# A change to a kernel

A Trainium2 kernel in raw Bass. Each change is traced through the code before it is run; then its result is given, and at the end why.

## The inputs

From the reference program:

~~~python
D_MODEL = 1024
BATCH = 1
SEQ = 256
DEPTH = 2
RET_HEADS = 4
RET_DK = 128
RET_DV = 128
RET_CHUNK = 128
ROPE_BASE = 10000.0
RET_QK_W = RET_HEADS * RET_DK
RET_V_W = RET_HEADS * RET_DV
POOL_WINDOWS = (2, 4, 8, 16)
POOL_GROUPS = 4
POOL_GROUP_DIM = 128
POOL_W = POOL_GROUPS * POOL_GROUP_DIM
SSM_HEADS = 16
SSM_HEAD_DIM = 64
SSM_INNER = SSM_HEADS * SSM_HEAD_DIM
SSM_GROUPS = 2
SSM_STATE = 128
SSM_CONV = 4
SSM_CHUNK = 128
SSM_XBC = SSM_INNER + 2 * SSM_GROUPS * SSM_STATE
FOX_HEADS = 4
FOX_HEAD_DIM = 128
FOX_BLOCK = 128
FOX_W = FOX_HEADS * FOX_HEAD_DIM
N_BRANCH = 4
D_FF = 2816
N_SUBLAYERS = 3
RMS_EPS = 1e-6
GN_EPS = 1e-5
IN_SIZES = (RET_QK_W, RET_QK_W, RET_V_W, RET_V_W, POOL_W, SSM_INNER, SSM_XBC, SSM_HEADS, FOX_W, FOX_W, FOX_W, FOX_HEADS, N_BRANCH * D_MODEL)
IN_WIDTH = 2 * RET_QK_W + 2 * RET_V_W + POOL_W + SSM_INNER + SSM_XBC + SSM_HEADS + 3 * FOX_W + FOX_HEADS + N_BRANCH * D_MODEL
F32 = jnp.float32
_drawn_inputs = setup_inputs
def setup_inputs(seed: int = 0) -> dict:
    key = jax.random.key(seed)
    ks = jax.random.split(key, 24)
    nrm = jax.random.normal
    L, D = DEPTH, D_MODEL
    dt0 = jnp.exp(jax.random.uniform(ks[15], (L, SSM_HEADS), minval=np.log(1e-3), maxval=np.log(1e-1)))
    return {
        "x": nrm(ks[0], (BATCH, SEQ, D), F32),
        "c": nrm(ks[1], (BATCH, D), F32),
        "w_ada": nrm(ks[2], (L, D, 3 * N_SUBLAYERS * D), F32) * D ** -0.5,
        "b_ada": nrm(ks[3], (L, 3 * N_SUBLAYERS * D), F32) * 0.01,
        "norm_pre": 1.0 + 0.05 * nrm(ks[4], (L, N_SUBLAYERS, D), F32),
        "norm_post": 1.0 + 0.05 * nrm(ks[5], (L, N_SUBLAYERS, D), F32),
        "w_ffn_in": nrm(ks[6], (L, 2, D, 2 * D_FF), F32) * D ** -0.5,
        "w_ffn_out": nrm(ks[7], (L, 2, D_FF, D), F32) * D_FF ** -0.5,
        "w_in": nrm(ks[8], (L, D, IN_WIDTH), F32) * D ** -0.5,
        "b_forget": 2.0 + 0.5 * nrm(ks[9], (L, FOX_HEADS), F32),
        "pool_w": nrm(ks[10], (L, POOL_GROUPS, POOL_GROUP_DIM, POOL_GROUP_DIM), F32) * POOL_GROUP_DIM ** -0.5,
        "pool_scale": 1.0 + 0.1 * nrm(ks[11], (L, POOL_W), F32),
        "conv_w": nrm(ks[12], (L, SSM_CONV, SSM_XBC), F32) * SSM_CONV ** -0.5,
        "conv_b": nrm(ks[13], (L, SSM_XBC), F32) * 0.01,
        "dt_bias": dt0 + jnp.log(-jnp.expm1(-dt0)),
        "a_log": jnp.log(jax.random.uniform(ks[14], (L, SSM_HEADS), minval=1.0, maxval=16.0)),
        "d_skip": 1.0 + 0.1 * nrm(ks[16], (L, SSM_HEADS), F32),
        "ssm_norm": 1.0 + 0.05 * nrm(ks[17], (L, SSM_INNER), F32),
        "w_ret_out": nrm(ks[18], (L, RET_V_W, D), F32) * RET_V_W ** -0.5,
        "w_pool_out": nrm(ks[19], (L, POOL_W, D), F32) * POOL_W ** -0.5,
        "w_ssm_out": nrm(ks[20], (L, SSM_INNER, D), F32) * SSM_INNER ** -0.5,
        "w_fox_out": nrm(ks[21], (L, FOX_W, D), F32) * FOX_W ** -0.5,
        "w_out": nrm(ks[22], (L, D, D), F32) * D ** -0.5,
    }
def setup_inputs(seed=0):
    import zlib
    import numpy as np
    out = dict(_drawn_inputs(seed))
    spreads = {}
    factors = {'conv_b': 8.0, 'd_skip': 3.166, 'ssm_norm': 3.044, 'b_ada': 2.692, 'pool_scale': 2.704}
    for name, (base, spread) in spreads.items():
        noise = np.random.default_rng([zlib.crc32(name.encode()), seed]).standard_normal(out[name].shape)
        drawn = base * np.exp(spread * noise) if base else spread * noise
        out[name] = __import__('jax').numpy.asarray(drawn.astype(out[name].dtype))
    for name, factor in factors.items():
        out[name] = (out[name] * factor).astype(out[name].dtype)
    return out
~~~

## The kernel

This version passes the check below. Parts that the changes do not touch are left out, as marked.

~~~python
from contextlib import ExitStack
import numpy as np
import concourse.bass as bass
from concourse import mybir
F32 = mybir.dt.float32
F32R = mybir.dt.float32r
I32 = mybir.dt.int32
ACT = mybir.ActivationFunctionType
ALU = mybir.AluOpType
AX_X = mybir.AxisListType.X
P = 128
D = 1024
T = 256
TT = T // P
KD = D // P
DEPTH = 2
FF = 2816
KF = FF // P
# ... lines 19 to 21 left out
HALF = 512
# ... lines 23 to 25 left out
SUBS = 3 * DEPTH
UNITS = KF // 2
N_IN = 4 * UNITS
N_FFN = N_IN + KF
# ... lines 30 to 47 left out
N_MIX = WOUT + KD
# ... lines 49 to 53 left out
COUNT = [N_MIX if s % 3 == 1 else N_FFN for s in range(SUBS)]
BASE = [sum(COUNT[:s]) for s in range(SUBS + 1)]
CHUNKS = BASE[SUBS]
def landings(g):
    s = max(i for i in range(SUBS) if BASE[i] <= g)
    return 2 if s % 3 == 1 and g - BASE[s] == at_unit("dtff") else 1
LANDED = [16 * sum(landings(h) for h in range(g % N_RAW, g + 1, N_RAW)) for g in range(CHUNKS)]
def splits_on_pool(g):
    s = max(i for i in range(SUBS) if BASE[i] <= g)
# ... lines 63 to 69 left out
def ada_places(s):
    places = {}
    if s == 0:
        for i in range(ADA_FIRST, 24):
# ... lines 74 to 84 stand in the diff
V_SSMN, V_PSC, V_CB, V_CW, V_B20, V_ALOG, V_DSK = (0, 8, 12, 24, 72, 92, 108)
V_N = 116
def constant_table():
    t = np.zeros((P, K_N), np.float32)
# ... lines 89 to 95 left out
    half = P // 2
# ... lines 97 to 112 left out
class Signal:
    def __init__(self, sem, per):
        self.sem, self.per = sem, per
    def at(self, turn, n):
        return turn * self.per + n
class Order:
    def __init__(self, eng, sem):
        self.eng, self.sem, self.n = eng, sem, 0
# ... lines 121 to 141 left out
def build(nc, x_d, c_d, w_ada, b_ada, norm_pre, norm_post, w_ffn_in, w_ffn_out, w_in, pool_w, w_ret_out, w_pool_out,
          w_ssm_out, w_fox_out, w_out, vecs_d, consts_d, out_d):
    with ExitStack() as ctx:
        ctx.enter_context(nc.allow_non_contiguous_dma(reason="small per-layer vectors"))
        cursor = [(nc.sbuf_base + 63) // 64 * 64]
        def at(name, shape, dt, offset):
            return nc.alloc_sbuf_tensor_at(name, shape, dt, offset=offset)
# ... lines 149 to 153 left out
        def sb(name, shape, dt=F32):
            off = cursor[0]
            cursor[0] += nbytes(shape)
            assert cursor[0] <= nc.sbuf_usable_end, (name, cursor[0])
            return at(name, shape, dt, off), off
        def sem(name):
# ... lines 160 to 167 stand in the diff
        KC, _ = sb("consts", [P, K_N])
        VECS, _ = sb("vectors", [P, DEPTH, V_N])
        ACC, _ = sb("ada_acc", [P, 3 * D])
        SLAB, _ = sb("ada_slab", [P, 2, D])
        AROW, _ = sb("scale_row", [P, D])
        GROW, _ = sb("gate_row", [P, D])
        CS, _ = sb("c_silu", [P, KD])
        ONE, _ = sb("one", [P, 2])
        SY, _ = sb("y_square_sums", [P, 2 * TT])
        SX, _ = sb("x_square_sums", [P, 2 * TT])
        NV, _ = sb("newton_v", [P, 8])
        NT, _ = sb("newton_t", [P, 8])
        NH, _ = sb("newton_nh", [P, TT])
        SV, _ = sb("square_part", [P, TT])
        RT, _ = sb("root", [P, TT])
        EPS, _ = sb("eps", [P, 1])
        DUMMY, _ = sb("dummy", [P, 1])
        DG, _ = sb("rstd_diagonal", [P, TT, P])
        RB, _ = sb("rstd_tok", [P, TT])
        TB, _ = sb("newton_tb", [P, TT])
        RSTD, _ = sb("rstd", [P, 8])
        RSSM, _ = sb("rstd_ssm", [P, TT])
        Z20, _ = sb("z20", [P, 2, 20])
        E20, _ = sb("e20", [P, 2, 20])
        S20, _ = sb("s20", [P, 2, 20])
        Q20, _ = sb("q20", [P, 2, 20])
        R20, _ = sb("r20", [P, 2, 20])
        DTV, _ = sb("dt", [P, 2, 16])
        DA, _ = sb("da", [P, 2, 20])
        AEXP, _ = sb("a_exp", [P, 20])
        ACUM, _ = sb("a_cum", [P, 2, 20])
        MX, _ = sb("fox_max", [P, 2, HEADS])
        SUM, _ = sb("fox_sum", [P, 2, HEADS])
        RIN, _ = sb("fox_rsum", [P, 2, HEADS])
# ... lines 202 to 208 left out
        AH, _ = wk("act_hi", [P, KF, T], F32R)
        AL, _ = wk("act_lo", [P, KF, T], F32R)
        GS, _ = wk("gate_silu", [P, 2, 2, T])
        A32, _ = wk("act_full", [P, 2, 2, T])
        cursor_work[0] = work
        PSLAB, _ = wk("ada_slab_first", [P, ADA_FIRST, D])
        cursor_work[0] = work
        SZ, _ = wk("z_silu", [P, 8, T])
# ... lines 217 to 222 left out
        FV, _ = wk("fox_v", [P, TT, HEADS * P])
# ... lines 224 to 238 left out
        SCF = [at(f"scratch_t{b}", [P, HEADS, T], F32, scr_off + b * HEADS * 384 * 4) for b in range(2)]
        SQS = at("squares_ssd", [P, 8, T], F32, xdt_off)
        CB = at("c_b_products", [P, 2, 384], F32, rk_off)
        PM = at("pool_m", [P, P * HEADS], F32, rq_off)
# ... lines 243 to 248 stand in the diff
            return VECS[:, l, a:a + n]
        ident = con(K_ID, P)
        one = ONE[:, 0:1]
        ones = one.to_broadcast([P, P])
        def part(n):
            return ACC[:, n * D:(n + 1) * D]
# ... lines 255 to 267 left out
        a_ok = Signal(sem("scale_row_ready"), 1)
        g_ps = Signal(sem("gate_row_in_psum"), 1)
        g_ok = Signal(sem("gate_row_ready"), 1)
# ... lines 271 to 275 left out
        yrt_ok = Signal(sem("y_root_ready"), 2)
        xrt_ok = Signal(sem("x_root_ready"), 2)
        part_ok = Signal(sem("square_part_ready"), 4)
        f_ok = Signal(sem("x_scaled_ready"), 2)
# ... lines 280 to 285 stand in the diff
        al_ok = Signal(sem("act_lo_ready"), UNITS)
        fv_ok = Signal(sem("fox_v_ready"), 1)
        fq_ok = Signal(sem("fox_q_ready"), 1)
        fk_ok = Signal(sem("fox_k_ready"), 1)
# ... lines 290 to 375 left out
        def _(sp):
# ... lines 377 to 421 left out
            def bias(t, n, order):
                sp.wait_ge(acc_zero.sem, acc_zero.at(t, order + 1))
                col = (t % 3) * 3 * D + n * D
                sp.dma_start(part(n)[0:1, :], b_ada[t // 3:t // 3 + 1, col:col + D]).then_inc(bias_landed[n].sem, 16)
# ... lines 426 to 453 left out
            steps = [(0, i) for i in range(ADA_FIRST, 24)] + [(t, i) for t in range(1, SUBS) for i in range(24)]
# ... lines 455 to 460 left out
            for s in range(SUBS):
                l = s // 3
                for c in range(COUNT[s]):
                    chunk(BASE[s] + c + N_RAW)
                    if s + 1 < SUBS and c == 3:
                        pre_row(s + 1)
                        bias(s + 1, 1, 0)
                        bias(s + 1, 0, 1)
                    if c == 1:
                        post_row(s)
                    if s == 0 and c in (30, 40, 50):
                        dst, src, sig = small_inputs[(c - 30) // 10]
                        sp.dma_start(dst, src).then_inc(sig, 16)
                    if s + 1 < SUBS and c == (18 if s == 0 else 6):
                        bias(s + 1, 2, 2)
                    if s % 3 == 1 and c == 6:
                        sp.wait_ge(fv_ok.sem, fv_ok.at(l, 1))
                        sp.dma_start(PM[:].rearrange("c (g d) -> c g d", g=HEADS),
                                     pool_w[l].rearrange("g c d -> c g d")).then_inc(pm_ok.sem, 16)
                    for step in asked.get((s, c), ()):
                        slab(*step)
            for tt in range(TT):
                for half in range(2):
                    cs = slice(half * HALF, (half + 1) * HALF)
                    sp.wait_ge(x_ok.sem, x_ok.at(SUBS - 1, 2 * tt + half + 1))
                    sp.dma_start(out_d[0, tt * P:(tt + 1) * P, cs], X[:, tt, cs]).then_inc(stored, 16)
            sp.wait_ge(stored, 32 * TT)
        @block.tensor
        def _(pe):
            mm = pe.matmul
# ... lines 491 to 493 left out
            def tok(tt):
                return slice(tt * P, (tt + 1) * P)
            def ffn_in(s, c):
                g = BASE[s] + c
                u, q = c // 4, c % 4
                if c == 0:
                    pe.wait_ge(hh_ok.sem, hh_ok.at(s, 3))
                    pe.wait_ge(hl_ok.sem, hl_ok.at(s, 1))
# ... lines 502 to 529 stand in the diff
                    out = PS[:, 4 + 2 * tt + half, :]
                    cs = slice(half * HALF, (half + 1) * HALF)
                    mm(out, hi[:, k, tok(tt)], wh[:, cs], start=first, stop=False)
                    mm(out, hi[:, k, tok(tt)], wl[:, cs], start=False, stop=False)
                    ins = mm(out, lo[:, k, tok(tt)], wh[:, cs], start=False, stop=last)
                return ins
            def out_chunks(s, c0, n, hi, lo, before):
                for k in range(n - TAIL):
                    before(k)
                    wh, wl = weights(BASE[s] + c0 + k)
                    for tt in range(TT):
                        ins = rows_out(wh, wl, hi, lo, k, tt, k == 0, False)
                    ins.then_inc(w_used, 1)
                for tt in range(TT):
                    for k in range(n - TAIL, n):
                        if tt == 0:
                            before(k)
                        wh, wl = weights(BASE[s] + c0 + k)
                        ins = rows_out(wh, wl, hi, lo, k, tt, False, k == n - 1)
# ... lines 549 to 552 left out
            def shifts(b, tt, last=False):
# ... lines 554 to 557 left out
                for k in range(KD):
                    ins = mm(PS[:, 2 * tt + k // 4, (k % 4) * P:(k % 4 + 1) * P], part(0)[:, k * P:(k + 1) * P], ones,
# ... lines 560 to 562 left out
            def h_turn(b, tt, first=False):
                pe.wait_ge(f_ok.sem, f_ok.at(b, tt + 1))
                for half in range(2):
                    for k in range(4 * half, 4 * half + 4):
                        ins = mm(PS[:, 2 * tt + half, (k % 4) * P:(k % 4 + 1) * P], Y[:, tt, k * P:(k + 1) * P], DG[:, tt, :],
# ... lines 568 to 570 left out
            def scale_sums(t, bank):
                pe.wait_ge(ada_used.sem, ada_used.at(t, 8))
                for half in range(2):
                    cs = slice(half * HALF, (half + 1) * HALF)
                    ins = mm(PS[:, bank + half, :], ones, part(1)[:, cs], start=True, stop=True)
                ins.then_inc(a_ps.sem, 1)
            def first_scale_rows():
                pe.wait_ge(bias_landed[1].sem, bias_landed[1].at(0, 16))
                for half in range(2):
                    cs = slice(half * HALF, (half + 1) * HALF)
                    mm(PS[:, 4 + half, :], ones, part(1)[:, cs], start=True, stop=False)
                for k in range(KD):
                    pe.wait_ge(ada_first[k], 16)
                    for half in range(2):
                        cs = slice(half * HALF, (half + 1) * HALF)
# ... lines 586 to 601 stand in the diff
                    shifts(s, 0)
                    h_turn(s, 0)
                    shifts(s, 1)
# ... lines 605 to 622 stand in the diff
            def scores(q, k, h):
                mm(PS[:, 4 + h, 0:T], k[:, h, 0:P], q[:, h, :], start=True, stop=True)
                return mm(PS[:, 4 + h, T:384], k[:, h, P:T], q[:, h, P:T], start=True, stop=True)
            def weighted(v, s, h):
                out = quad(4)[:, h, :]
                mm(out, v[:, 0, h * P:(h + 1) * P], s[:, h, 0:T], start=True, stop=False)
                return mm(out[:, P:T], v[:, 1, h * P:(h + 1) * P], s[:, h, T:384], start=False, stop=True)
            def decay_rows(h, out):
                mm(out[:, 0:P], DA[:, 0, h:h + 1].to_broadcast([P, P]), con(K_T0, P), start=True, stop=True)
                return mm(out[:, P:T], DA[:, 1, h:h + 1].to_broadcast([P, P]), con(K_T1, P), start=True, stop=True)
            def merged_turn(layer, p):
                bank = 4 if p == 0 else 0
                for k in range(4):
                    for tt in range(TT):
                        col = (k % 2) * T + tt * P
                        ins = pe.transpose(PS[:, bank + k // 2, col:col + P],
                                           Y[:, tt, p * HALF + k * P:p * HALF + (k + 1) * P], ident)
                ins.then_inc(mt_ps.sem, 1)
            def mixer_core(layer, c):
                if c == 14:
                    if layer == 0:
                        pe.wait_ge(small_landed, 16 * N_SMALL)
                    pe.wait_ge(g_ok.sem, g_ok.at(3 * layer + 1, 1))
                    pe.wait_ge(da_ok.sem, da_ok.at(layer, 1))
                    mm(PS[:, 4, 0:20], con(K_T0, P), DA[:, 0, :], start=True, stop=True)
                    mm(PS[:, 5, 0:20], con(K_T1, P), DA[:, 1, :], start=True, stop=True).then_inc(acum_ps.sem, 1)
# ... lines 649 to 658 left out
                if c == 28:
                    pe.wait_ge(xdt_ok.sem, xdt_ok.at(layer, 1))
                    pe.wait_ge(xbc_ok.sem, xbc_ok.at(layer, 3))
                    for g in range(2):
                        mm(PS[:, 6 + g, 0:T], XBC[:, 8 + g, 0:P], XBC[:, 10 + g, :], start=True, stop=True)
                        ins = mm(PS[:, 6 + g, T:384], XBC[:, 8 + g, P:T], XBC[:, 10 + g, P:T], start=True, stop=True)
# ... lines 665 to 667 left out
                    for g in range(HEADS):
                        src = PW if g % 2 == 0 else SCF[1]
                        ins = mm(quad(4)[:, g, :], PM[:, g * P:(g + 1) * P], src[:, g, :], start=True, stop=True)
# ... lines 671 to 772 left out
            def token_chunk(g, j, banks, hi, lo, kn, tts, ks, cols=HALF):
                wh, wl = weights(g)
                for kk in ks:
                    k = len(ks) * j + kk
                    cs = slice(kk * cols, (kk + 1) * cols)
# ... lines 778 to 783 left out
            def mixer(s):
# ... lines 785 to 789 left out
                for j in range(4):
# ... lines 791 to 794 left out
                    if j % 2 == 0:
                        pe.wait_ge(hl_ok.sem, hl_ok.at(s, j // 2 + 1))
                    token_chunk(BASE[s] + j, j, 6, HH, HL, KD, (0,), range(2))
                pe.wait_ge(hl_ok.sem, hl_ok.at(s, 4))
                for j in range(4):
                    token_chunk(BASE[s] + j, j, 6, HH, HL, KD, (1,), range(2)).then_inc(w_used, 1)
# ... lines 801 to 804 left out
                for i, (name, col, n, by_token) in enumerate(MIX):
# ... lines 806 to 808 left out
                    for j in range(n):
# ... lines 810 to 812 left out
                        if name == "dtff":
                            token_chunk(g, 0, 2 * pair, HH, HL, KD, (0, 1), range(KD), 20).then_inc(w_used, 1)
# ... lines 815 to 827 left out
                        wh, wl = weights(g)
                        for kk in range(2):
                            k = 2 * j + kk
                            for t in range(4):
                                out = PS[:, 2 * pair + t // 2, (t % 2) * T:(t % 2 + 1) * T]
                                cs = slice(kk * HALF + t * P, kk * HALF + (t + 1) * P)
# ... lines 834 to 862 left out
                out_chunks(s, WOUT, KD, YSH, YSL, before)
# ... lines 864 to 870 left out
            for s in range(SUBS):
# ... lines 872 to 876 left out
        def _(act):
            fn = act.activation
            state = {"next": 0}
            def split_to(g):
                while state["next"] <= min(g, CHUNKS - 1):
# ... lines 882 to 886 left out
                    width = KD * 20 if landings(n) == 2 else D
                    fn(WH[:, n % N_HI, 0:width], RAW[:, n % N_RAW, 0:width], ACT.Copy).then_inc(w_hi, 1)
            def done(g):
                act.wait_ge(w_used, g)
            def y_square(b, tt):
# ... lines 892 to 898 stand in the diff
                    act.wait_ge(ysq_ok.sem, ysq_ok.at(s, 2))
                for half in range(2):
                    if half:
                        act.wait_ge(yg_ok.sem, yg_ok.at(s, 2 * tt + 1))
                    n = 2 * tt + half
                    fn(PS[:, 2 + half, :], PS[:, 4 + n, :], ACT.Square, accum_out=SY[:, n:n + 1]).then_inc(ysq_ok.sem, 1)
                    if half == 0:
                        act.wait_ge(ysq_ok.sem, ysq_ok.at(s, n + 1))
                        fn(SV[:, tt:tt + 1], SY[:, n:n + 1], ACT.Identity, scale=1.0 / D, bias=EPS[:]).then_inc(part_ok.sem, 1)
                act.wait_ge(ysq_ok.sem, ysq_ok.at(s, 2 * tt + 2))
                act.wait_ge(part_ok.sem, parts(s + 1, 0, tt))
                fn(RT[:, tt:tt + 1], SY[:, 2 * tt + 1:2 * tt + 2], ACT.Sqrt, scale=1.0 / D, bias=SV[:, tt:tt + 1])\
                    .then_inc(yrt_ok.sem, 1)
            def x_square(b, tt):
                for half in range(2):
# ... lines 914 to 919 left out
                    cs = slice(half * HALF, (half + 1) * HALF)
                    fn(PS[:, (4 + n) if b else 6 + half, :], X[:, tt, cs], ACT.Square, accum_out=SX[:, n:n + 1])\
                        .then_inc(xsq_ok.sem, 1)
                    if half == 0:
                        act.wait_ge(xsq_ok.sem, xsq_ok.at(b, n + 1))
                        fn(SV[:, tt:tt + 1], SX[:, n:n + 1], ACT.Identity, scale=1.0 / D, bias=EPS[:]).then_inc(part_ok.sem, 1)
                act.wait_ge(xsq_ok.sem, xsq_ok.at(b, 2 * tt + 2))
                act.wait_ge(part_ok.sem, parts(b, 1, tt))
                fn(RT[:, tt:tt + 1], SX[:, 2 * tt + 1:2 * tt + 2], ACT.Sqrt, scale=1.0 / D, bias=SV[:, tt:tt + 1])\
                    .then_inc(xrt_ok.sem, 1)
            def parts(b, which, tt):
                if b == 0:
                    return tt + 1
                return 2 + 4 * (b - 1) + (2 * tt if b < SUBS else tt) + which + 1
            def h_hi(b, tt):
                for half in range(2):
                    act.wait_ge(t_ps.sem, t_ps.at(b, 2 * tt + half + 1))
                    fn(HH[:, 4 * half:4 * half + 4, tt * P:(tt + 1) * P],
                       PS[:, 2 * tt + half, :].rearrange("p (k t) -> p k t", k=4), ACT.Copy).then_inc(hh_ok.sem, 1)
            def boundary(s):
                n, ts = BASE[s + 1], BASE[s + 1] - TAIL
                split_to(ts + N_HI - 1)
                fn(DUMMY[:], one, ACT.Sqrt)
                y_square(s + 1, 0)
                if s + 1 == SUBS:
# ... lines 945 to 950 left out
                h_hi(s + 1, 0)
                x_square(s + 1, 1)
                split_to(ts + N_HI + 2)
                h_hi(s + 1, 1)
            def ffn(s):
                f = 2 * (s // 3) + (s % 3) // 2
# ... lines 957 to 970 stand in the diff
                    split_to(g + 5)
                boundary(s)
            def mixer(s):
                layer = s // 3
                n_gate, n_sz, n_xbc = 0, 0, 0
                for c in range(N_MIX - TAIL):
                    g = BASE[s] + c
                    ended = [i for i, m in enumerate(MIX) if MIX_AT[i] + m[2] == c]
                    if ended:
# ... lines 980 to 983 left out
                        tiles = quad(2 * pair)
                        if name == "fv":
                            done(g)
                            fn(FV[:], PS[:, 6:8, :], ACT.Copy).then_inc(fv_ok.sem, 1)
                        if name in ("pu", "fq", "fk"):
                            done(g)
                            dst, sig = {"pu": (PU, pu_ok), "fq": (FQ, fq_ok), "fk": (FK, fk_ok)}[name]
                            fn(dst[:], tiles, ACT.Copy).then_inc(sig.sem, 1)
                        if name == "rv":
                            done(g)
                            fn(RV[:], both, ACT.Copy).then_inc(rv_ok.sem, 1)
                        if name == "rg":
                            done(g)
                            fn(RG[:], tiles, ACT.Silu).then_inc(rg_ok.sem, 1)
                        if name == "sz":
                            done(g)
                            fn(SZ[:, 4 * n_sz:4 * n_sz + 4, :], tiles, ACT.Silu).then_inc(sz_ok.sem, 1)
                            n_sz += 1
                        if name == "xbc":
                            done(g)
                            for t in range(4):
                                k = 4 * n_xbc + t
                                ins = fn(XBC[:, k, :], tiles[:, t, :], ACT.Identity, scale=vec(layer, V_CW + 36 + k),
# ... lines 1007 to 1009 left out
                        if name in ("rq", "rk"):
                            done(g)
# ... lines 1012 to 1015 left out
                            fn(SWAP[0:64, :, :], PS[64:128, 2 * pair:2 * pair + 2, :].rearrange("p b (h i) -> p (b h) i", h=2),
                               ACT.Copy)
                            fn(SWAP[64:128, :, :], PS[0:64, 2 * pair:2 * pair + 2, :].rearrange("p b (h i) -> p (b h) i", h=2),
                               ACT.Copy).then_inc(swap_ok.sem, 1)
                        if name == "gate":
                            done(g)
# ... lines 1022 to 1027 left out
                            fn(GATE[:], both, ACT.Sigmoid).then_inc(gate_ok.sem, 1)
                            n_gate += 1
                    for n in range(3):
                        if c == 16 + 4 * n:
                            act.wait_ge(conv_ok.sem, conv_ok.at(layer, n + 1))
                            fn(XBC[:, 4 * n:4 * n + 4, :], XBC[:, 4 * n:4 * n + 4, :], ACT.Silu).then_inc(xbc_ok.sem, 1)
                    if c == 6:
# ... lines 1035 to 1037 left out
                        fn(E20[:], E20[:], ACT.Exp, scale=-1.0).then_inc(e_ok.sem, 1)
                        fn(AEXP[:, 0:16], vec(layer, V_ALOG, 16), ACT.Exp).then_inc(aexp_ok.sem, 1)
                    if c == 29:
                        act.wait_ge(cb_ps.sem, cb_ps.at(layer, 1))
                        fn(CB[:], PS[:, 6:8, 0:384], ACT.Copy).then_inc(cb_ok.sem, 1)
                    if c == 30:
                        act.wait_ge(yp32_ok.sem, yp32_ok.at(layer, 1))
                        fn(YPH[:], SCF[0][:], ACT.Copy).then_inc(yph_ok.sem, 1)
                    for q in range(4):
                        if c == 32 + 4 * q:
                            act.wait_ge(seg_ok.sem, seg_ok.at(layer, q + 1))
                            fn(SCR[:, q % 2, :, :], SCR[:, q % 2, :, :], ACT.Exp).then_inc(lm_ok.sem, 1)
                    if c == 55:
                        act.wait_ge(ys_ok.sem, ys_ok.at(layer, 4))
                        fn(SQS[:], SZ[:], ACT.Square).then_inc(ssm_sq.sem, 1)
# ... lines 1053 to 1064 left out
                    if c == 67:
                        act.wait_ge(fpt_ps.sem, fpt_ps.at(layer, 1))
                        fn(SCR[:, 0, :, :], PS[:, 4:8, 0:384], ACT.Copy).then_inc(fpt_ok.sem, 1)
                    if c == 69:
                        act.wait_ge(fo_ps.sem, fo_ps.at(layer, 1))
                        fn(YFH[:], quad(4), ACT.Copy).then_inc(yfh_ok.sem, 1)
                    if c == 76:
                        act.wait_ge(ro_ps.sem, ro_ps.at(layer, 1))
                        fn(SCF[0][:], quad(4), ACT.Copy).then_inc(ro_ok.sem, 1)
                    if c == 82:
                        act.wait_ge(rc_ok.sem, rc_ok.at(layer, 1))
                        fn(SCF[1][:], SCF[0][:], ACT.Square).then_inc(rsq_ok.sem, 1)
                    if c == 90:
                        act.wait_ge(yr32_ok.sem, yr32_ok.at(layer, 1))
                        fn(YRH[:], SCF[0][:], ACT.Copy).then_inc(yrh_ok.sem, 1)
# ... lines 1080 to 1085 left out
            def merged_hi(layer, p):
                act.wait_ge(mt_ps.sem, mt_ps.at(layer, p + 1))
                fn(YSH[:, 4 * p:4 * p + 4, :], quad(4 if p == 0 else 0), ACT.Copy).then_inc(mh_ok.sem, 1)
            act.wait_ge(c_landed, 16)
            fn(CS[:], CS[:], ACT.Silu).then_inc(c_ok, 1)
# ... lines 1091 to 1094 left out
            h_hi(0, 0)
            h_hi(0, 1)
            split_to(4)
            for s in range(SUBS):
# ... lines 1099 to 1103 left out
        def _(dve):
            chain = Order(dve, dve_order)
            state = {"next": 0}
            def split_to(g):
                while state["next"] <= min(g, CHUNKS - 1):
# ... lines 1109 to 1113 left out
                    width = KD * 20 if landings(n) == 2 else D
                    dve.tensor_tensor(WL[:, n % N_RAW, 0:width], RAW[:, n % N_RAW, 0:width], WH[:, n % N_HI, 0:width],
                                      ALU.subtract).then_inc(w_lo, 1)
            def done(g):
                dve.wait_ge(w_used, g)
            def ada_step(t, i):
# ... lines 1120 to 1132 left out
                dve.scalar_tensor_tensor(part(n), slab, CS[:, k:k + 1], part(n), ALU.mult, ALU.add)\
                    .then_inc(ada_used.sem, 1)
            def scale_row(t, bank):
                dve.wait_ge(a_ps.sem, a_ps.at(t, 1))
# ... lines 1137 to 1147 stand in the diff
                chain(dve.tensor_scalar(nh, sums[:, 2 * tt:2 * tt + 1], -0.5 / D, -0.5 * RMS_EPS, ALU.mult, ALU.add))
            def root(tt, sums):
                nh, r, t = NH[:, tt:tt + 1], RB[:, tt:tt + 1], TB[:, tt:tt + 1]
                chain(dve.scalar_tensor_tensor(nh, sums[:, 2 * tt + 1:2 * tt + 2], -0.5 / D, nh, ALU.mult, ALU.add))
                return nh, r, t
            def refined(nh, r, t, tt):
                chain(dve.reciprocal(r, RT[:, tt:tt + 1]))
                chain(dve.scalar_tensor_tensor(t, r, nh, r, ALU.mult, ALU.mult))
                chain(dve.scalar_tensor_tensor(r, t, 1.5, r, ALU.add, ALU.mult))
            def y_gate(b, tt):
                s = b - 1
                if tt == 0:
                    dve.wait_ge(y0_ps.sem, y0_ps.at(s, 1))
                    dve.wait_ge(g_ok.sem, g_ok.at(s, 1))
                else:
                    done(BASE[s + 1])
                for half in (1, 0):
                    if half == 0:
                        dve.wait_ge(ysq_ok.sem, ysq_ok.at(s, 2 * tt + 1))
                    cs = slice(half * HALF, (half + 1) * HALF)
                    dve.tensor_tensor(Y[:, tt, cs], PS[:, 4 + 2 * tt + half, :], GROW[:, cs], ALU.mult).then_inc(yg_ok.sem, 1)
            def x_update(b, tt):
# ... lines 1170 to 1175 left out
                for half in range(2):
                    dve.wait_ge(yg_ok.sem, yg_ok.at(s, 2 * tt + 2 - half))
                    cs = slice(half * HALF, (half + 1) * HALF)
                    dve.scalar_tensor_tensor(X[:, tt, cs], Y[:, tt, cs], RB[:, tt:tt + 1], X[:, tt, cs], ALU.mult, ALU.add)\
                        .then_inc(x_ok.sem, 1)
            def x_scale(b, tt):
                if tt == 0:
                    dve.wait_ge(a_ok.sem, a_ok.at(b, 1))
                if b == 0:
                    dve.wait_ge(x_landed[tt], 16)
                for half in range(2):
                    if b:
                        dve.wait_ge(x_ok.sem, x_ok.at(b - 1, 2 * tt + half + 1))
                    cs = slice(half * HALF, (half + 1) * HALF)
                    dve.tensor_tensor(Y[:, tt, cs], X[:, tt, cs], AROW[:, cs], ALU.mult)
# ... lines 1191 to 1201 left out
            def h_lo(b, tt, halves=(0, 1)):
                for half in halves:
                    n = 2 * tt + half + 1
                    dve.wait_ge(hh_ok.sem, hh_ok.at(b, n))
                    hs = slice(4 * half, 4 * half + 4)
                    ts = slice(tt * P, (tt + 1) * P)
                    dve.tensor_tensor(HL[:, hs, ts], PS[:, 2 * tt + half, :].rearrange("p (k t) -> p k t", k=4),
                                      HH[:, hs, ts], ALU.subtract).then_inc(hl_ok.sem, 1)
            def boundary(s):
# ... lines 1211 to 1214 left out
                if b == SUBS:
# ... lines 1216 to 1224 left out
                if b % 3 == 1:
                    h_lo(b, 0)
# ... lines 1227 to 1230 left out
                else:
# ... lines 1232 to 1234 left out
                    h_lo(b, 0)
                h_lo(b, 1)
            def ffn(s):
                f = 2 * (s // 3) + (s % 3) // 2
                places = ada_places(s)
# ... lines 1240 to 1262 stand in the diff
            def branch(layer, i, n):
                name, col, _, _ = MIX[i]
                done(BASE[3 * layer + 1] + MIX_AT[i] + MIX[i][2])
                dve.wait_ge(gate_ok.sem, gate_ok.at(layer, n + 1))
# ... lines 1267 to 1276 left out
                else:
                    dve.tensor_tensor(GATE[:], GATE[:], src, ALU.mult).then_inc(gmul_ok.sem, 1)
                    if n == 7:
                        dve.wait_ge(gmul_ok.sem, gmul_ok.at(layer, 6))
                        dve.tensor_tensor(out, out, GATE[:], ALU.add).then_inc(last_merged.sem, 1)
# ... lines 1282 to 1285 left out
            def newton(src, v, r, t, scale, eps):
                chain(dve.tensor_scalar(v, src, scale, eps, ALU.mult, ALU.add))
                chain(dve.tensor_scalar(r.bitcast(I32), v.bitcast(I32), -0.5, float(0x5f3759df), ALU.mult, ALU.add))
                for it in range(3):
                    chain(dve.scalar_tensor_tensor(t, r, -0.5, r, ALU.mult, ALU.mult))
                    chain(dve.scalar_tensor_tensor(t, t, 1.0, v, ALU.mult, ALU.mult))
                    ins = dve.scalar_tensor_tensor(r, t, 1.5, r, ALU.add, ALU.mult)
# ... lines 1293 to 1295 left out
            def mixer(s):
# ... lines 1297 to 1299 left out
                for c in range(N_MIX - TAIL):
                    g = BASE[s] + c
                    ended = [i for i, m in enumerate(MIX) if MIX_AT[i] + m[2] == c]
                    if ended:
# ... lines 1304 to 1306 left out
                        tiles = quad(2 * pair)
                        if name in ("xbc", "rq", "rk"):
                            split_to(g + 4)
                        if name == "dtff":
                            done(g)
                            if layer == 0:
                                dve.wait_ge(small_landed, 16 * N_SMALL)
                            chain(dve.tensor_tensor(Z20[:], PS[:, 2:4, 0:20],
                                                    vec(layer, V_B20, 20).unsqueeze(1).to_broadcast([P, 2, 20]), ALU.add))
# ... lines 1316 to 1332 left out
                        if name in ("rq", "rk"):
# ... lines 1334 to 1337 left out
                            dve.tensor_tensor((RK if n else RQ)[:], tiles, cos, ALU.mult).then_inc(rcos_ok.sem, 1)
# ... lines 1339 to 1506 left out
        def _(pool):
# ... lines 1508 to 1515 left out
            def zero(t, n):
                pool.memset(part(n), 0.0).then_inc(acc_zero.sem, 1)
# ... lines 1518 to 1560 left out
            def rotate(layer, n):
# ... lines 1562 to 1565 left out
                pool.tensor_tensor(dst[:], dst[:], SWAP[:], ALU.add).then_inc(rot_ok.sem, 1)
            def squares_summed(layer):
# ... lines 1568 to 1570 left out
                pool.tensor_tensor(SQS[:, 0, :], SQS[:, 0, :], SQS[:, 1, :], ALU.add).then_inc(ssq_ok.sem, 1)
            def merge(layer, n):
                half = slice((n % 2) * HALF, (n % 2 + 1) * HALF)
                pool.wait_ge(gmul_ok.sem, gmul_ok.at(layer, n + 1))
                pool.tensor_tensor(Y[:, :, half], Y[:, :, half], GATE[:], ALU.add).then_inc(merged.sem, 1)
# ... lines 1576 to 1626 left out
~~~

## The check

Each version is built for the chip and then run in the instruction-level simulator with its race detector on. The run must end, and the outputs must be finite and agree with the reference within bounds. A version can fail by a data race, a semaphore race, a deadlock, NaN or inf, wrong values, a read of memory that it has not written, or a refusal by the build. The simulator fills memory that was never written with NaN and refuses most reads of bytes that still belong to an earlier tile.

## Change 1, to the kernel above

~~~diff
--- before.py
+++ after.py
@@ -74,11 +74,11 @@
             places.setdefault(2 + i - ADA_FIRST, []).append((0, i))
     if s + 1 < SUBS:
         for i in range(24):
-            c = int(50 + 2.1 * i) if s % 3 == 1 else int(16 + 1.75 * i) if s == 0 else 10 + 2 * i
+            c = int(50 + 2.1 * i) if s % 3 == 1 else int(16 + 1.8 * i) if s == 0 else int(6 + 2.2 * i)
             places.setdefault(c, []).append((s + 1, i))
     return places
 ADA_AT = {step: (s, c) for s in range(SUBS) for c, steps in ada_places(s).items() for step in steps}
-A_SUM_FFN = 34
+A_SUM_FFN = N_IN + 4
 K_ID, K_NEGT, K_ZERO, K_NEGF, K_T0, K_T1, K_COS, K_SIN, K_FIX, K_MEAN, K_DEC = (
     0, 128, 256, 384, 512, 640, 768, 1024, 1280, 1344, 1472)
 K_N = K_DEC + HEADS * 384
@@ -160,8 +160,7 @@
             return ctx.enter_context(nc.semaphore(name))
         X, _ = sb("x_res", [P, TT, D])
         Y, _ = sb("y_tok", [P, TT, D])
-        HH, _ = sb("h_hi", [P, KD, T], F32R)
-        HL, _ = sb("h_lo", [P, KD, T], F32R)
+        HP, _ = sb("h_hi_lo", [P, KD, 2, T], F32R)
         RAW, raw_off = sb("w_raw", [P, N_RAW, D])
         WL = at("w_lo", [P, N_RAW, D], F32R, raw_off)
         WH, _ = sb("w_hi", [P, N_HI, D], F32R)
@@ -243,6 +242,7 @@
         PS = ctx.enter_context(nc.psum_tensor("ps", [P, 8, HALF], F32))
         def quad(b):
             return PS[:, b:b + 2, :].rearrange("p b (h i) -> p (b h) i", h=2)
+        HH, HL = HP[:, :, 0, :], HP[:, :, 1, :]
         def con(a, n):
             return KC[:, a:a + n]
         def vec(l, a, n=1):
@@ -280,6 +280,10 @@
         t_ps = Signal(sem("h_in_psum"), 4)
         hh_ok = Signal(sem("h_hi_ready"), 4)
         hl_ok = Signal(sem("h_lo_ready"), 4)
+        glo_ok = Signal(sem("gate_lo_half_copied"), UNITS)
+        ulo_ok = Signal(sem("up_lo_half_copied"), UNITS)
+        gsum_ok = Signal(sem("gate_halves_added"), UNITS)
+        usum_ok = Signal(sem("up_halves_added"), UNITS)
         gs_ok = Signal(sem("gate_silu_ready"), UNITS)
         a32_ok = Signal(sem("act_full_ready"), UNITS)
         ah_ok = Signal(sem("act_hi_ready"), UNITS)
@@ -502,28 +506,26 @@
                 if c == 1:
                     pe.wait_ge(hl_ok.sem, hl_ok.at(s, 4))
                 f = 2 * (s // 3) + (s % 3) // 2
+                if u == 1 and q == 0 and s:
+                    pe.wait_ge(g_ok.sem, g_ok.at(s, 1))
                 if u >= 2 and q == 0:
-                    pe.wait_ge(gs_ok.sem, gs_ok.at(f, u - 1))
+                    pe.wait_ge(gsum_ok.sem, gsum_ok.at(f, u - 1))
                 if u >= 2 and q == 2:
-                    pe.wait_ge(a32_ok.sem, a32_ok.at(f, u - 1))
+                    pe.wait_ge(usum_ok.sem, usum_ok.at(f, u - 1))
                 wh, wl = weights(g)
-                bank = 2 * (u % 2) + q // 2
-                tiles = [(kk, t) for kk in range(4) for t in range(2)]
-                def halves(kk, t):
-                    k = 4 * (q % 2) + kk
-                    cs = slice(kk * T + t * P, kk * T + (t + 1) * P)
-                    return PS[:, bank, t * T:(t + 1) * T], k, cs
-                for kk, t in tiles:
-                    out, k, cs = halves(kk, t)
-                    mm(out, wh[:, cs], HH[:, k, :], start=(k == 0 and t == 0), stop=False)
-                    if c:
-                        mm(out, wh[:, cs], HL[:, k, :], start=False, stop=False)
-                    ins = mm(out, wl[:, cs], HH[:, k, :], start=False, stop=(c != 0 and k == KD - 1 and t == 1))
+                bank = 4 * (u % 2) + 2 * (q // 2)
+                tiles = [(4 * (q % 2) + kk, t, slice(kk * T + t * P, kk * T + (t + 1) * P)) for kk in range(4) for t in range(2)]
+                for k, t, cs in tiles:
+                    mm(PS[:, bank + t, 0:T], wl[:, cs], HH[:, k, :], start=(k == 0), stop=False)
+                    if c == 0:
+                        mm(PS[:, bank + t, 0:T], wh[:, cs], HH[:, k, :], start=False, stop=False)
+                    else:
+                        ins = mm(PS[:, bank + t, :], wh[:, cs], HP[:, k, :, :].rearrange("p a t -> p (a t)"), start=False,
+                                 stop=(k == KD - 1))
                 if c == 0:
                     pe.wait_ge(hl_ok.sem, hl_ok.at(s, 3))
-                    for kk, t in tiles:
-                        out, k, cs = halves(kk, t)
-                        ins = mm(out, wh[:, cs], HL[:, k, :], start=False, stop=False)
+                    for k, t, cs in tiles:
+                        ins = mm(PS[:, bank + t, T:2 * T], wh[:, cs], HL[:, k, :], start=False, stop=False)
                 ins.then_inc(w_used, 1)
             def rows_out(wh, wl, hi, lo, k, tt, first, last):
                 for half in range(2):
@@ -586,16 +588,16 @@
                         ins = mm(PS[:, 4 + half, :], CS[:, k:k + 1].to_broadcast([P, P]), PSLAB[:, k, cs],
                                  start=False, stop=(k == KD - 1))
                 ins.then_inc(a_ps.sem, 1)
-            def gate_sums(t):
+            def gate_sums(t, bank):
                 pe.wait_ge(ada_used.sem, ada_used.at(t, 24))
                 for half in range(2):
                     cs = slice(half * HALF, (half + 1) * HALF)
-                    ins = mm(PS[:, 4 + half, :], ones, part(2)[:, cs], start=True, stop=True)
+                    ins = mm(PS[:, bank + half, :], ones, part(2)[:, cs], start=True, stop=True)
                 ins.then_inc(g_ps.sem, 1)
             def gate_row_sums(b):
                 pe.wait_ge(yg_ok.sem, yg_ok.at(b - 1, 2))
                 pe.wait_ge(xsq_ok.sem, xsq_ok.at(b, 2))
-                gate_sums(b)
+                gate_sums(b, 4)
             def ffn(s):
                 f = 2 * (s // 3) + (s % 3) // 2
                 if s:
@@ -605,18 +607,16 @@
                     gate_row_sums(s)
                     h_turn(s, 1)
                 for c in range(N_IN):
-                    if s == 0 and c == 12:
-                        gate_sums(0)
-                    if c == A_SUM_FFN and s + 1 < SUBS:
-                        pe.wait_ge(g_ok.sem, g_ok.at(s, 1))
-                        scale_sums(s + 1, 4)
                     ffn_in(s, c)
                 def before(k):
                     if k == 0:
-                        if s + 1 < SUBS:
-                            pe.wait_ge(a_ok.sem, a_ok.at(s + 1, 1))
-                        else:
-                            pe.wait_ge(g_ok.sem, g_ok.at(s, 1))
+                        pe.wait_ge(usum_ok.sem, usum_ok.at(f, UNITS - 1))
+                    if s == 0 and k == 3:
+                        pe.wait_ge(usum_ok.sem, usum_ok.at(f, UNITS))
+                        gate_sums(0, 0)
+                    if s + 1 < SUBS and N_IN + k == A_SUM_FFN:
+                        pe.wait_ge(usum_ok.sem, usum_ok.at(f, UNITS))
+                        scale_sums(s + 1, 2)
                     if k % 2 == 0:
                         pe.wait_ge(al_ok.sem, al_ok.at(f, k // 2 + 1))
                 out_chunks(s, N_IN, KF, AH, AL, before)
@@ -892,7 +892,7 @@
                 s = b - 1
                 if tt == 0:
                     act.wait_ge(y0_ps.sem, y0_ps.at(s, 1))
-                    if s % 3 == 1 and b < SUBS:
+                    if b < SUBS:
                         act.wait_ge(a_ok.sem, a_ok.at(b, 1))
                 else:
                     done(BASE[s + 1])
@@ -957,14 +957,22 @@
                 for c in range(N_FFN - TAIL):
                     g = BASE[s] + c
                     u = c // 4
+                    if c % 4 == 0 and 1 <= u <= UNITS:
+                        done(g)
+                        if u >= 3:
+                            act.wait_ge(al_ok.sem, al_ok.at(f, u - 2))
+                        up = 4 * ((u - 1) % 2) + 2
+                        fn(A32[:, (u - 1) % 2, :, :], PS[:, up:up + 2, T:2 * T], ACT.Copy).then_inc(ulo_ok.sem, 1)
                     if c % 4 == 2 and c < N_IN:
                         done(g)
                         if u >= 2:
                             act.wait_ge(a32_ok.sem, a32_ok.at(f, u - 1))
                         elif s == 0:
                             act.wait_ge(ada_used.sem, ada_used.at(0, ADA_FIRST))
-                        fn(GS[:, u % 2, :, :], PS[:, 2 * (u % 2), :].rearrange("p (a t) -> p a t", a=2), ACT.Silu)\
-                            .then_inc(gs_ok.sem, 1)
+                        fn(GS[:, u % 2, :, :], PS[:, 4 * (u % 2):4 * (u % 2) + 2, T:2 * T], ACT.Copy).then_inc(glo_ok.sem, 1)
+                    if c % 4 == 3 and c < N_IN:
+                        act.wait_ge(gsum_ok.sem, gsum_ok.at(f, u + 1))
+                        fn(GS[:, u % 2, :, :], GS[:, u % 2, :, :], ACT.Silu).then_inc(gs_ok.sem, 1)
                     if c % 4 == 1 and 1 <= u <= UNITS:
                         act.wait_ge(a32_ok.sem, a32_ok.at(f, u))
                         fn(AH[:, 2 * u - 2:2 * u, :], A32[:, (u - 1) % 2, :, :], ACT.Copy).then_inc(ah_ok.sem, 1)
@@ -1137,11 +1145,11 @@
                 dve.wait_ge(pre_landed.sem, pre_landed.at(t, 16))
                 row = AROW[:].rearrange("p (b n) -> p b n", b=2)
                 dve.scalar_tensor_tensor(row, PS[:, bank:bank + 2, :], 1.0, row, ALU.add, ALU.mult).then_inc(a_ok.sem, 1)
-            def gate_row(t):
+            def gate_row(t, bank=4):
                 dve.wait_ge(g_ps.sem, g_ps.at(t, 1))
                 dve.wait_ge(post_landed.sem, post_landed.at(t, 16))
                 row = GROW[:].rearrange("p (b n) -> p b n", b=2)
-                dve.scalar_tensor_tensor(row, PS[:, 4:6, :], 1.0 if t % 3 == 1 else 0.5, row, ALU.mult, ALU.mult)\
+                dve.scalar_tensor_tensor(row, PS[:, bank:bank + 2, :], 1.0 if t % 3 == 1 else 0.5, row, ALU.mult, ALU.mult)\
                     .then_inc(g_ok.sem, 1)
             def negative_half(tt, sums):
                 nh = NH[:, tt:tt + 1]
@@ -1240,23 +1248,33 @@
                 for c in range(N_FFN - TAIL):
                     g = BASE[s] + c
                     u = c // 4 - 1
+                    if c % 4 == 2 and c < N_IN:
+                        done(g)
+                        v = u + 1
+                        dve.wait_ge(glo_ok.sem, glo_ok.at(f, v + 1))
+                        dve.tensor_tensor(GS[:, v % 2, :, :], PS[:, 4 * (v % 2):4 * (v % 2) + 2, 0:T], GS[:, v % 2, :, :],
+                                          ALU.add).then_inc(gsum_ok.sem, 1)
                     if c % 4 == 0 and 0 <= u < UNITS:
                         done(g)
+                        dve.wait_ge(ulo_ok.sem, ulo_ok.at(f, u + 1))
+                        up = 4 * (u % 2) + 2
+                        dve.tensor_tensor(A32[:, u % 2, :, :], PS[:, up:up + 2, 0:T], A32[:, u % 2, :, :], ALU.add)\
+                            .then_inc(usum_ok.sem, 1)
                         dve.wait_ge(gs_ok.sem, gs_ok.at(f, u + 1))
-                        if u >= 2:
-                            dve.wait_ge(al_ok.sem, al_ok.at(f, u - 1))
-                        dve.tensor_tensor(A32[:, u % 2, :, :], GS[:, u % 2, :, :],
-                                          PS[:, 2 * (u % 2) + 1, :].rearrange("p (a t) -> p a t", a=2), ALU.mult)\
+                        dve.wait_ge(usum_ok.sem, usum_ok.at(f, u + 1))
+                        dve.tensor_tensor(A32[:, u % 2, :, :], A32[:, u % 2, :, :], GS[:, u % 2, :, :], ALU.mult)\
                             .then_inc(a32_ok.sem, 1)
-                    if c % 4 == 2 and 0 <= u < UNITS:
+                    if c % 4 == 3 and 0 <= u < UNITS:
                         dve.wait_ge(ah_ok.sem, ah_ok.at(f, u + 1))
                         dve.tensor_tensor(AL[:, 2 * u:2 * u + 2, :], A32[:, u % 2, :, :], AH[:, 2 * u:2 * u + 2, :],
                                           ALU.subtract).then_inc(al_ok.sem, 1)
                     split_to(g + 4)
-                    if c == (13 if s == 0 else 3):
+                    if c == 2 and s:
                         gate_row(s)
+                    if c == N_IN + 4 and s == 0:
+                        gate_row(0, 0)
                     if c == A_SUM_FFN + 1 and s + 1 < SUBS:
-                        scale_row(s + 1, 4)
+                        scale_row(s + 1, 2)
                     for t, i in places.get(c, ()):
                         ada_step(t, i)
                 boundary(s)
~~~

### Trace

1. Hunks in order.
- `ada_places`: new positions. For s=0 the (1,i) steps sit at int(16+1.8i); for the other FFN sublayers at int(6+2.2i). `A_SUM_FFN` goes from 34 to N_IN+4. With KF=22, UNITS=11 and N_IN=44, that is 48.
- `HH` and `HL` become views of one tile `HP` [P, KD, 2, T], of the same total size.
- Four signals are added: `glo_ok`, `ulo_ok`, `gsum_ok`, `usum_ok`.
- `ffn_in`: two banks per gate or up group (bank+t), 0:T for the hi moving half and T:2T for the lo half; new waits.
- `gate_sums` takes a bank. For s=0 it moves from c=12 to `before(3)`. `scale_sums` moves to k=4, banks 2 and 3.
- ACT `y_square`: the `a_ok` wait now covers every b<SUBS.
- ACT ffn: Copies of the lo halves to A32 and GS; Silu in place in SBUF.
- DVE `gate_row` takes a bank. The DVE ffn adds the halves, multiplies in SBUF, and moves the gate and scale rows.

2. Written bits in `ffn_in`. For k=0, `mm(PS[:, bank + t, 0:T], wl..., start=(k == 0))` clears the bits of the whole bank. The 512-column `wh` product then adds in 0:T and overwrites in T:2T, where the bits are clear. k=1..7 add in both halves. At c=0 the T:2T half is written by the later HL loop, with bits clear at k=0 and set at k=1..3. Chunk 1 (k=4..7) adds. t=0 and t=1 lie in different banks. The sums are right. A 512-column fp32 output fills exactly one bank.

3. Operands. `HP[:, k, :, :]` flattened is 512 contiguous elements. The DVE add takes one PSUM input (0:T) and one SBUF input, A32 or GS. The ACT copies write SBUF fp32. All are legal for their engines.

4. Banks at c=0. Chunk 0 waits for `hh_ok.at(s, 3)` and `hl_ok.at(s, 1)`, then writes banks 0 and 1. Before the change it wrote bank 0 only. `h_lo(b, 0)` half 1 reads `PS[:, 1, :]` and raises `hl_ok` to 2. Does anything order that read before the t=1 matmul? `hl_ok` 1 does not, and `hh_ok` 3 covers only ACT. The remaining candidate is the weights wait on `w_lo`: if DVE splits chunk BASE[s] after `h_lo`, the read is ordered. That position is in left-out lines for DVE. For s=0, ACT prints `h_hi(0, 0)`, `h_hi(0, 1)`, then `split_to(4)`, which may be the first split and may hide the gap there. A conflict is possible and remains open.

5. Banks later. u=0 up uses banks 2 and 3 at c=2, after `hl_ok` 4. u=1 uses 4 to 7. The gate row in 4,5 is protected by the `g_ok` wait at u=1, q=0 for s>0. DVE produces it at c=2, which needs only chunks 0 and 1, so that wait ends. u=2 gate waits `gsum_ok` 1 and u=2 up waits `usum_ok` 1. Each DVE add follows its ACT copy through `glo_ok` or `ulo_ok`, so both readers of a bank are finished and never overlap.

6. Output phase. Unit 9 lies in banks 4..7, and k=0 waits `usum_ok` 10. Unit 10 lies in 0..3; k=3 and k=4 wait `usum_ok` 11 before writing 0,1 and 2,3. These closings hold.

7. SBUF reuse. The ACT copy to A32 for unit 2 (c=12) waits `al_ok` 1, raised by DVE at c=7. The GS copy for u=2 waits `a32_ok` 1, raised at c=4. No cycle appears in these.

8. `gate_sums(0)` now comes much later. Who depends on it? It reads part(2) of ACC for t=0. The t=1 accumulation reuses the same part(2): it is zeroed on the Pool by `zero(t, n)`, then the bias row arrives, then DVE accumulates. The memset for t=1 must follow PE's read of t=0, or it would destroy the row. The Pool's wait is in left-out lines, but a correct clear must come after `gate_sums(0)`, which signals through `g_ps`.

9. SP's side, printed and unchanged: for s=0, at c==18, `bias(s + 1, 2, 2)` runs. Its first line is `sp.wait_ge(acc_zero.sem, acc_zero.at(t, order + 1))` with t=1, order=2, the third clear of turn 1, that of part(2). SP is one in-order stream, so it stops there until that memset. Before the change PE ran `gate_sums(0)` at c=12, ahead of chunk 18.

10. What has SP issued by then? The loop runs `chunk(BASE[s] + c + N_RAW)` for c=0..18, so weights up to chunk 18+N_RAW. The new `gate_sums(0, 0)` stands in `before(3)`, behind `ffn_in` 0..43 and output chunks 44, 45, 46. PE therefore needs chunk 46 landed, so N_RAW ≥ 28 would be required.

11. Can N_RAW be 28? RAW costs 4 KiB per slot: 112 KiB. Besides that per partition: X 8, Y 8, HP 16, KC about 12 (3008 words), ACC 12, SLAB 8, AROW 4, GROW 4, AH 22, AL 22. That is already about 228 KiB without WH, against about 208 KiB usable as the Trainium skill's SBUF page gives it. N_RAW is thus below 28, whatever the left-out constant is.

12. The cycle with real roles: SP at c=18 waits for the Pool's clear of part(2). The Pool waits for PE's `gate_sums(0)` at k=3. PE waits at the latest at chunk 19+N_RAW for weights that SP has not issued. ACT then stops in `split_to` for want of landed chunks. Nothing breaks the cycle. The added `usum_ok` wait is not the cause. Only if the Pool's clear were tied to something earlier than the read would SP go on, and then the memset would race with `gate_sums(0)`'s read of part(2).

13. Remaining places. DVE's `ada_step(1, 16)` at c=int(44.8)=44 follows the `usum_ok` 11 increment and `split_to(48)` in that trip, so it adds no cycle of its own. The last step is at c=57 for s=0; whether the loop reaches it depends on TAIL, whose value is left out. `y_square`'s extra `a_ok` wait is met by `scale_row` at c=49. For the FFN sublayers with s≥2, `gate_row_sums` still comes before the chunks, so bias at c=6 is satisfied.

14. Weighing. The stop in the first sublayer holds on every schedule, given the Pool clear that correct reuse of part(2) demands. The bank 1 overlap at c=0 is possible earlier but rests on unseen split positions. The forecast is that the run stops making progress in sublayer 0, with a race on bank 1 as the main alternative.

Verdict before the run: it deadlocks (chance of passing: 4 in 100).

### Result

The version failed with a data race.

~~~text
PsumBankConflict: PSUM bank conflict (core 0): PE WRITE(ps) and the earlier DVE READ(ps) both use PSUM bank 1, partitions 0-31, and nothing orders them: the earlier instruction is DVE instruction #31 and engine PE is only synchronized with DVE instructions through #30.
Prior Instruction I-13162 : DVE TensorTensor wait:S[h_hi_ready]>=2 out=[dt.float32r@h_hi_lo_51_set+2304:[[4096, 128], [512, 4], [1, 128]]] in=[dt.float32@ps_set+512:[[4096, 128], [1, 512]], dt.float32r@h_hi_lo_51_set+2048:[[4096, 128], [512, 4], [1, 128]]] op=AluOpType.subtract  update:S[h_lo_ready]++1
Current Instruction I-1518 :  PE Matmult out=[dt.float32@ps_set+512:[[4096, 128], [1, 256]]] in=[dt.float32r@h_hi_lo_51_set:[[4096, 128], [1, 256]], dt.float32r@w_lo_53_set+128:[[8192, 128], [1, 128]]] start_tensor_calc=True stop_tensor_calc=False tile_size=(128, 128) tile_position=(0, 0) 
~~~

## Trying a fix

Step 4: DVE I-13162 reads bank 1 after `h_hi_ready` 2 and raises `h_lo_ready` to 2; PE I-1518 writes it knowing DVE only through #30. PE needs count 2. Steps 8 to 12 name a likely second fault, cured by returning `gate_sums(0)` to chunk 12.

~~~diff
--- before.py
+++ after.py
@@ -503,9 +503,9 @@
                 if c == 0:
                     pe.wait_ge(hh_ok.sem, hh_ok.at(s, 3))
-                    pe.wait_ge(hl_ok.sem, hl_ok.at(s, 1))
+                    pe.wait_ge(hl_ok.sem, hl_ok.at(s, 2))
                 if c == 1:
                     pe.wait_ge(hl_ok.sem, hl_ok.at(s, 4))
                 f = 2 * (s // 3) + (s % 3) // 2
-                if u == 1 and q == 0 and s:
+                if (s and c == 4) or (s == 0 and c == 14):
                     pe.wait_ge(g_ok.sem, g_ok.at(s, 1))
                 if u >= 2 and q == 0:
@@ -608,11 +608,11 @@
                     h_turn(s, 1)
                 for c in range(N_IN):
+                    if s == 0 and c == 12:
+                        pe.wait_ge(usum_ok.sem, usum_ok.at(f, 2))
+                        gate_sums(0, 6)
                     ffn_in(s, c)
                 def before(k):
                     if k == 0:
                         pe.wait_ge(usum_ok.sem, usum_ok.at(f, UNITS - 1))
-                    if s == 0 and k == 3:
-                        pe.wait_ge(usum_ok.sem, usum_ok.at(f, UNITS))
-                        gate_sums(0, 0)
                     if s + 1 < SUBS and N_IN + k == A_SUM_FFN:
                         pe.wait_ge(usum_ok.sem, usum_ok.at(f, UNITS))
@@ -1272,6 +1272,6 @@
                     if c == 2 and s:
                         gate_row(s)
-                    if c == N_IN + 4 and s == 0:
-                        gate_row(0, 0)
+                    if c == 13 and s == 0:
+                        gate_row(0, 6)
                     if c == A_SUM_FFN + 1 and s + 1 < SUBS:
                         scale_row(s + 1, 2)
~~~

Count 2 follows the bank 1 read, and DVE reaches it without PE's chunk 0. At chunk 12 banks 6 and 7 are free once `usum_ok` is 2; PE rewrites them at chunk 14 only after `g_ok`, raised in DVE's trip 13. SP's bias wait at c=18 can then end. The risk is in left-out lines: split depths, slab requests and TAIL against the last step, now at 57. No tile grows. Chance of passing: 77 in 100.

The patched version stopped with an error in the simulator.

~~~text
RuntimeError: I-1561: start=False matmul into ps accumulates into some of its elements and overwrites others (their has_written bits differ): an earlier matmul of the group wrote a different footprint
~~~

### A second try, on top of the first

The bank 1 conflict is gone, and an error it hid shows: I-1561 is a `start=False` matmul that adds to some elements and overwrites others. From chunk 2 on, a group that begins at k=0 issues the `wl` product into `0:T` with `start=(k == 0)`, which clears the bank's bits and sets only 256 columns. The `wh` product over `HP[:, k, :, :]` then covers 512: set bits in `0:T`, clear ones in `T:2T`. Step 2 found the sums right, but the simulator refuses one matmul over mixed bits. Chunk 0 is spared, since its halves go separately, and chunk 1 finds all bits set. A repair must open each such group with the full 512 columns, so at k=0 the wide product goes first with `start=True`; later k keep their order, and the last full-width `stop`.

~~~diff
--- before.py
+++ after.py
@@ -517,8 +517,10 @@
                 tiles = [(4 * (q % 2) + kk, t, slice(kk * T + t * P, kk * T + (t + 1) * P)) for kk in range(4) for t in range(2)]
                 for k, t, cs in tiles:
-                    mm(PS[:, bank + t, 0:T], wl[:, cs], HH[:, k, :], start=(k == 0), stop=False)
+                    if c and k == 0:
+                        mm(PS[:, bank + t, :], wh[:, cs], HP[:, k, :, :].rearrange("p a t -> p (a t)"), start=True, stop=False)
+                    ins = mm(PS[:, bank + t, 0:T], wl[:, cs], HH[:, k, :], start=(c == 0 and k == 0), stop=False)
                     if c == 0:
                         mm(PS[:, bank + t, 0:T], wh[:, cs], HH[:, k, :], start=False, stop=False)
-                    else:
+                    elif k:
                         ins = mm(PS[:, bank + t, :], wh[:, cs], HP[:, k, :, :].rearrange("p a t -> p (a t)"), start=False,
                                  stop=(k == KD - 1))
~~~

At k=0 the wide product now sets the bits of all 512 columns, so the `wl` product adds in `0:T`, and every later wide product adds throughout. Chunk 0 keeps its order: its HL loop meets clear bits at k=0 and set ones after. Product counts and waits are unchanged. What remains is what the stop hid: the moved gate sums, split depths and TAIL in left-out lines, and rounding from a changed summing order, which is small. Chance of passing: 77 in 100.

The patched version passed the check.

The run confirms that the whole patched version passes; it was not run on a chip. `hl_ok.at(s, 2)` cures the race and gives up no more than overlap with one subtraction. Opening each later group full width ends the refusal; by the PSUM rule the sums were right without it, so this part meets a rule of the simulator and mends no fault that a chip would meet. The second try's "must" is too strict: at k=0 the wide product could also go as two 256-column products, as chunk 0 has it. The return of `gate_sums(0)` and `gate_row(0)` to chunks 12 and 13 rests on the Pool's left-out wait: no run tested it alone, and it gives up the change's late gate row in sublayer 0.

## Why change 1 failed

The deciding rule is in the first message, and the Trainium skill's PSUM page agrees: a TensorE write against a VectorE access to one bank and quadrant is a hardware collision. In the passing kernel `bank = 2 * (u % 2) + q // 2` put both t halves of chunk 0 in bank 0, so a wait for the first `h_lo` subtraction was enough. A chip would be harmed where they overlap, by error and wrong reads. A matmul finishing before the read would also spoil HL.

The second fault has another rule, as its message puts it: here the simulator refuses a `start=False` matmul that adds to some of its elements and overwrites others. By the same page a chip decides this element by element, so step 2's sums stand there. Before the change every product of a group in `ffn_in`, in chunks after the first, was 256 columns wide. The first t=1 product of k=0, with start False, met clear bits throughout, and every other product with start False met set bits throughout, so none was mixed.

The trace in hindsight. Step 4 found the exact pair, the bank 1 read and the t=1 matmul, and then left it open because the weights wait might order them. Step 14 ranked it below the deadlock. The printed code spoke against that: the old wait value 1 matched the old single bank, the diff doubled the banks, and the value stayed. A weights wait orders this reader only if chunk 0's DVE split comes after it, and nothing printed before the run says so. The message rules it out: the conflicting matmul itself reads `w_lo`, yet PE is synchronized with DVE only through #30, one before the reader. It also falls in sublayer 0, so step 4's suggestion that the splits may hide the gap there was false. Chunk 0 also comes long before SP's stop at c=18, so the race is met first.

Step 2 described the mixed product, adding in `0:T` and overwriting in `T:2T`, and weighed only the sums, not whether the simulator accepts such a matmul.

The deadlock of steps 9 to 12 was never reached by a run. Its numbers recount: 46 - 18 = 28 slots, and about 228 KiB with 28 raw slots. It rests on a Pool clear that waits for the gate sums, which is not printed. In the patched version the sums stand before chunk 12 again, ahead of SP's stop, so its pass neither proves nor refutes that deadlock.

To carry over. When a matmul's output is spread over more PSUM banks, recount for each newly written bank which earlier reader's or writer's increment the preceding wait reaches. A wait value that fitted one bank need not cover the next. When products of different widths share a group, check that the simulator meets no `start=False` product over both set and clear bits; opening with a product that covers all the columns is one way, and splitting the wide one is another.
